# Convolution and latent-attention blocks with gated feed-forward layers and RMS norms

A Trainium2 kernel in Tile, and a series of changes to it. Each change is traced through the code, then its result is given.

The kernel keeps a 1024-token residual as eight transposed `h` tiles and runs a gated convolution, a feed-forward layer, latent attention and a second feed-forward layer over it. The operands of the projections and of attention are split into float32r high and low parts, and `gemm` adds three products per contraction block in PSUM; the norms' reciprocal roots come from `rstd`, for all but the last norm as a broadcast `R` tile. `run_groups` makes chunks in groups of up to three and runs `back_project` for a group after the next group's chunks are made. Tiles come from tagged pools with fixed slot counts (24 `act`, 4 `tmp`, 3 `ps2`, 2 `ps1`, 2 `whi` and 2 `wlo`), and a pool per phase is opened by `enter`. The framework derives all semaphores from tile accesses and gives a tile its slot at its first write, once an earlier tile of that tag has been released if all of that tag's slots are held.

## The inputs

The reference program's inputs, by name, type and shape:

~~~text
x: float32 [1, 1024, 1024]
positions: int32 [1, 1024]
conv_norm_g: float32 [1, 1024]
conv_w_in: float32 [1, 1024, 3072]
conv_w: float32 [1, 3, 1024]
conv_w_out: float32 [1, 1024, 1024]
conv_ffn_norm_g: float32 [1, 1024]
conv_ffn_w13: float32 [1, 1024, 5632]
conv_ffn_w2: float32 [1, 2816, 1024]
kv_norm_g: float32 [1024]
w_dkv: float32 [1024, 320]
kv_latent_norm_g: float32 [256]
w_ukv: float32 [256, 2048]
mla_norm_g: float32 [1, 1024]
mla_w_dq: float32 [1, 1024, 384]
mla_q_norm_g: float32 [1, 384]
mla_w_uq: float32 [1, 384, 1536]
mla_w_o: float32 [1, 1024, 1024]
mla_ffn_norm_g: float32 [1, 1024]
mla_ffn_w13: float32 [1, 1024, 5632]
mla_ffn_w2: float32 [1, 2816, 1024]
final_norm_g: float32 [1024]
~~~

## The kernel

This version passes the check below.

~~~python
from contextlib import ExitStack
import numpy as np
import concourse.bass as bass
import concourse.tile as tile
from concourse import mybir
from concourse._compat import with_exitstack
F32 = mybir.dt.float32
F32R = mybir.dt.float32r
I32 = mybir.dt.int32
AF = mybir.ActivationFunctionType
ALU = mybir.AluOpType
AX = mybir.AxisListType
P = 128
S = 1024
D = 1024
KD = D // P
DFF = 2816
KF = DFF // P
H = 8
ROPE = 64
KVL = 256
QL = 384
EPS = 1e-6
SCALE = float((128 + ROPE) ** -0.5)
FMAX = float(np.finfo(np.float32).max)
GROUP = 3
def _parts(value, nparts, bits):
    out, rest = [], value
    for _ in range(nparts):
        e = np.floor(np.log2(abs(rest)))
        q = 2.0 ** (e - bits + 1)
        a = np.floor(rest / q) * q
        out.append(float(a))
        rest -= a
    return out
@with_exitstack
def trunk(ctx, tc, aps, out):
    nc = tc.nc
    A = aps
    const = ctx.enter_context(tc.tile_pool(name="const", bufs=1))
    slots = ctx.enter_context(tc.tile_pool(name="slots", bufs=1))
    phase = {}
    def enter(name):
        if "stack" in phase:
            phase["stack"].close()
        phase["stack"] = ExitStack()
        phase["pool"] = phase["stack"].enter_context(tc.tile_pool(name=name, bufs=1))
    wpool = ctx.enter_context(tc.tile_pool(name="wpool", bufs=1))
    small = ctx.enter_context(tc.tile_pool(name="small", bufs=2))
    psum = ctx.enter_context(tc.tile_pool(name="psum", bufs=1, space=bass.MemoryType.PSUM))
    dram = ctx.enter_context(tc.tile_pool(name="dram", bufs=1, space=bass.MemoryType.DRAM))
    NSLOT = 24
    def slot(name, dt=F32, shape=None):
        return slots.tile(shape or [P, S], dt, name=name, tag="act", bufs=NSLOT)
    def pslot(name, tag, bufs, dt=F32, shape=None):
        return phase["pool"].tile(shape or [P, S], dt, name=name, tag=tag, bufs=bufs)
    def mslot(name, dt=F32R):
        return pslot(name, "m", 4 * GROUP, dt)
    def tmp(name, shape=None):
        return slots.tile(shape or [P, S], F32, name=name, tag="tmp", bufs=4)
    def ps2(name):
        return psum.tile([P, S], F32, name=name, tag="ps2", bufs=3)
    def ps1(name):
        return psum.tile([P, 512], F32, name=name, tag="ps1", bufs=2)
    def move(dst, src):
        nc.sync.dma_start(dst.bitcast(F32), src.bitcast(F32))
    def split(hi, lo, src, gain=None):
        if gain is None:
            nc.scalar.copy(out=hi, in_=src)
            nc.vector.tensor_tensor(lo, src, hi.bitcast(F32), ALU.subtract)
        else:
            nc.scalar.activation(hi, src, AF.Copy, scale=gain)
            nc.vector.scalar_tensor_tensor(lo, src, gain, hi.bitcast(F32), ALU.mult, ALU.subtract)
    WB = 3
    def weight(name, src, shape, parts=None):
        raw = wpool.tile([P, S], F32, name=name + "_raw", tag="wraw", bufs=WB)
        hi = wpool.tile([P, S], F32R, name=name + "_hi", tag="whi", bufs=2)
        lo = wpool.tile([P, S], F32R, name=name + "_lo", tag="wlo", bufs=2)
        n = int(np.prod(shape[1:]))
        if parts is not None:
            view = lambda t: t[:, :n].rearrange("p (k h m) -> p k h m", k=parts[0], h=parts[1])
            for k in range(parts[0]):
                nc.sync.dma_start(view(raw)[:, k], src[:, k])
            return raw, hi, lo, n, view
        view = (lambda t: t[:, :n].rearrange("p (k m) -> p k m", m=shape[2])) if len(shape) == 3 else (lambda t: t[:, :n])
        nc.sync.dma_start(view(raw), src)
        return raw, hi, lo, n, view
    def wcols(name, w, c0, kc, width=P):
        raw, hi, lo, n, view = weight(name, w.rearrange("(k p) n -> p k n", p=P)[:, :, c0:c0 + width], [P, kc, width])
        split(hi[:, :n], lo[:, :n], raw[:, :n])
        return view(hi), view(lo)
    def gemm(ps, wh, wl, xh, xl, kc, first=True, last=True, width=S):
        halves = [slice(a, min(a + 512, width)) for a in range(0, width, 512)]
        for i, k in enumerate(kc):
            st, en = first and i == 0, last and i == len(kc) - 1
            for hs in halves:
                nc.tensor.matmul(ps[:, hs], lhsT=wh(k), rhs=xh(k)[:, hs], start=st, stop=False)
            for hs in halves:
                nc.tensor.matmul(ps[:, hs], lhsT=wh(k), rhs=xl(k)[:, hs], start=False, stop=False)
            for hs in halves:
                nc.tensor.matmul(ps[:, hs], lhsT=wl(k), rhs=xh(k)[:, hs], start=False, stop=en)
    ident = const.tile([P, P], F32, name="ident")
    nc.sync.dma_start(ident, A["ident"])
    cmask = const.tile([P, P], F32, name="cmask")
    nc.sync.dma_start(cmask, A["cmask"])
    ones = const.tile([P, P], F32, name="ones")
    nc.vector.memset(ones, 1.0)
    vrows = const.tile([P, P], F32, name="vrows")
    nc.vector.memset(vrows, 0.0)
    col, r0 = {}, 0
    for nm in ("conv_norm_g", "conv_w", "conv_ffn_norm_g", "kv_norm_g", "mla_norm_g", "kv_latent_norm_g",
               "mla_q_norm_g", "mla_ffn_norm_g", "final_norm_g"):
        a = A[nm]
        if len(a.shape) == 3:
            a = a.rearrange("a b c -> (a b c)")
        elif len(a.shape) == 2:
            a = a.rearrange("a b -> (a b)")
        n = a.shape[0] // P
        nc.sync.dma_start(vrows[r0:r0 + n, :], a.rearrange("(r p) -> r p", p=P))
        col[nm] = r0
        r0 += n
    vps = ps1("vps")
    nc.tensor.transpose(vps[:, :P], vrows, ident)
    vec = const.tile([P, P], F32, name="vec")
    nc.vector.tensor_copy(vec, vps[:, :P])
    def gcol(nm, k):
        return vec[:, col[nm] + k:col[nm] + k + 1]
    def square_acc(acc, src, first):
        if first:
            nc.scalar.activation(acc, src, AF.Square)
        else:
            sq = tmp("sq")
            nc.scalar.activation(sq, src, AF.Square)
            nc.vector.tensor_tensor(acc, acc, sq, ALU.add)
    def rstd(acc, dim, bcast=True):
        sp = ps1("sp")
        for tb in range(S // P):
            nc.tensor.matmul(sp[:, tb:tb + 1], lhsT=acc[:, tb * P:(tb + 1) * P], rhs=ones[:, 0:1], start=True, stop=True)
        nt = S // P
        var = small.tile([P, nt], F32, name="var")
        nc.vector.tensor_scalar(var, sp[:, :nt], 1.0 / dim, EPS, ALU.mult, ALU.add)
        sd = small.tile([P, nt], F32, name="sd")
        nc.scalar.activation(sd, var, AF.Sqrt)
        r = small.tile([P, nt], F32, name="r")
        nc.vector.reciprocal(r, sd)
        e = small.tile([P, nt], F32, name="e")
        nc.vector.tensor_tensor(e, r, r, ALU.mult)
        nc.vector.tensor_tensor(e, e, var, ALU.mult)
        nc.vector.tensor_scalar(e, e, -0.5, 1.5, ALU.mult, ALU.add)
        rs = small.tile([P, nt], F32, name="rs")
        nc.vector.tensor_tensor(rs, r, e, ALU.mult)
        if not bcast:
            return rs
        dg = tmp("dg")
        dgv = dg.rearrange("p (a b) -> p a b", b=P)
        nc.vector.tensor_tensor(dgv, ident.unsqueeze(1).broadcast_to([P, nt, P]),
                                rs.unsqueeze(2).broadcast_to([P, nt, P]), ALU.mult)
        rp = ps2("rp")
        for hh in range(2):
            nc.tensor.matmul(rp[:, hh * 512:(hh + 1) * 512], lhsT=ones, rhs=dg[:, hh * 512:(hh + 1) * 512], start=True, stop=True)
        R = slots.tile([P, S], F32, name="R", tag="R", bufs=1)
        nc.scalar.copy(out=R, in_=rp)
        return R
    class Stream:
        def __init__(self):
            self.h = [None] * KD
        def ready(self, k, gain):
            if k == 0:
                self.xh, self.xl = [], []
                self.acc = slots.tile([P, S], F32, name="acc", tag="acc", bufs=1)
            xh, xl = slot("xh", F32R), slot("xl", F32R)
            split(xh, xl, self.h[k], gain)
            self.xh.append(xh)
            self.xl.append(xl)
            square_acc(self.acc, self.h[k], k == 0)
    st = Stream()
    enter("conv")
    x2 = A["x"].rearrange("a b c -> (a b) c")
    xt = []
    for tb in range(KD):
        t = mslot("xt", F32)
        nc.sync.dma_start(t, x2[tb * P:(tb + 1) * P, :])
        xt.append(t)
    for k in range(KD):
        pt = ps2("xps")
        for tb in range(KD):
            nc.tensor.transpose(pt[:, tb * P:(tb + 1) * P], xt[tb][:, k * P:(k + 1) * P], ident)
        st.h[k] = slot("h")
        nc.vector.tensor_copy(st.h[k], pt)
        st.ready(k, gcol("conv_norm_g", k))
    def add_h(n, ps):
        nc.vector.tensor_tensor(st.h[n], ps, st.h[n], ALU.add)
    def back_project(w, ks, mh, ml, final):
        wv = w.rearrange("(k p) n -> p k n", p=P)[:, ks[0]:ks[-1] + 1, :]
        for n in range(KD):
            if n % 2 == 0:
                raw, hi, lo, cnt, view = weight("w2", wv[:, :, n * P:(n + 2) * P], [P, len(ks), 2 * P])
                split(hi[:, :cnt], lo[:, :cnt], raw[:, :cnt])
                hi, lo = view(hi), view(lo)
            c = slice(n % 2 * P, n % 2 * P + P)
            ps = ps2("ps_o")
            gemm(ps, lambda i: hi[:, i, c], lambda i: lo[:, i, c], lambda i: mh[i], lambda i: ml[i], range(len(ks)))
            add_h(n, ps)
            if final is not None:
                final(n)
    def up_project(w, c):
        wh, wl = wcols("w1", w, c * P, KD)
        ps = ps2("ps_u")
        gemm(ps, lambda k: wh[:, k, :], lambda k: wl[:, k, :], lambda k: st.xh[k], lambda k: st.xl[k], range(KD))
        return ps
    def run_groups(nk, make, w2, final):
        groups = [list(range(a, min(a + GROUP, nk))) for a in range(0, nk, GROUP)]
        pend = None
        for g in groups:
            parts = [make(j) for j in g]
            if pend is not None:
                back_project(w2, pend[0], pend[1], pend[2], None)
            pend = (g, [p[0] for p in parts], [p[1] for p in parts])
        back_project(w2, pend[0], pend[1], pend[2], final)
    state = {"R": None, "n": 0}
    def get_R():
        if state["R"] is None:
            state["R"] = rstd(st.acc, D)
        return state["R"]
    w_in = A["conv_w_in"].rearrange("a k n -> (a k) n")
    def conv_chunk(j):
        psc = up_project(w_in, KD + j)
        R = get_R()
        c = tmp("c")
        nc.vector.tensor_tensor(c, psc, R, ALU.mult)
        psv = up_project(w_in, 2 * KD + j)
        v = tmp("v")
        nc.vector.tensor_tensor(v, psv, R, ALU.mult)
        z = tmp("z", [P, S + 2])
        nc.vector.memset(z[:, 0:2], 0.0)
        nc.vector.tensor_tensor(z[:, 2:], c, v, ALU.mult)
        cw = lambda k: gcol("conv_w", k * KD + j)
        nc.vector.tensor_scalar(c, z[:, 0:S], cw(0), None, ALU.mult)
        nc.vector.scalar_tensor_tensor(c, z[:, 1:S + 1], cw(1), c, ALU.mult, ALU.add)
        nc.vector.scalar_tensor_tensor(c, z[:, 2:S + 2], cw(2), c, ALU.mult, ALU.add)
        psb = up_project(w_in, j)
        nc.vector.tensor_tensor(v, psb, R, ALU.mult)
        nc.vector.tensor_tensor(c, c, v, ALU.mult)
        yh, yl = mslot("mh"), mslot("ml")
        split(yh, yl, c)
        return yh, yl
    run_groups(KD, conv_chunk, A["conv_w_out"].rearrange("a k n -> (a k) n"),
               lambda n: st.ready(n, gcol("conv_ffn_norm_g", n)))
    state["R"] = None
    def ffn(w13, w2, final):
        w13 = w13.rearrange("a k n -> (a k) n")
        w2 = w2.rearrange("a k n -> (a k) n")
        def chunk(j):
            psg = up_project(w13, j)
            R = get_R()
            g = tmp("g")
            nc.vector.tensor_tensor(g, psg, R, ALU.mult)
            nc.scalar.activation(g, g, AF.Silu)
            psu = up_project(w13, KF + j)
            u = tmp("u")
            nc.vector.tensor_tensor(u, psu, R, ALU.mult)
            nc.vector.tensor_tensor(g, g, u, ALU.mult)
            mh, ml = mslot("mh"), mslot("ml")
            split(mh, ml, g)
            return mh, ml
        run_groups(KF, chunk, w2, final)
        state["R"] = None
    hd = dram.tile([KD, P, S], F32, name="hd")
    def spill(n):
        st.ready(n, None)
        nc.sync.dma_start(hd[n], st.h[n])
    ffn(A["conv_ffn_w13"], A["conv_ffn_w2"], spill)
    def tables():
        invf = const.tile([P, 1], F32, name="invf")
        nc.sync.dma_start(invf, A["invf"])
        posi = slots.tile([P, S], I32, name="posi", tag="tmp", bufs=4)
        nc.sync.dma_start(posi, A["positions"].broadcast_to([P, S]))
        ang = tmp("ang")
        nc.vector.tensor_copy(ang, posi)
        nc.vector.tensor_scalar(ang, ang, invf, None, ALU.mult)
        two_pi = 2.0 * np.pi
        magic = 1.5 * 2.0 ** 23
        m = _parts(two_pi * 1024.0, 4, 11)
        p = _parts(two_pi, 4, 11)
        k1, k2 = tmp("k1"), tmp("k2")
        def rnd(dst, src, f):
            nc.vector.tensor_scalar(dst, src, f, magic, ALU.mult, ALU.add)
            nc.vector.tensor_scalar(dst, dst, -magic, None, ALU.add)
        def sub(k, part):
            nc.vector.scalar_tensor_tensor(ang, k, -part, ang, ALU.mult, ALU.add)
        rnd(k1, ang, 1.0 / (two_pi * 1024.0))
        sub(k1, m[0])
        sub(k1, m[1])
        rnd(k2, ang, 1.0 / two_pi)
        for q in range(2):
            sub(k2, p[q])
        for q in range(2, 4):
            sub(k1, m[q])
            sub(k2, p[q])
        rnd(k2, ang, 1.0 / two_pi)
        for q in range(4):
            sub(k2, p[q])
        lim = 3.1415925
        nc.vector.tensor_scalar(ang, ang, lim, -lim, ALU.min, ALU.max)
        sin = slot("sin")
        nc.scalar.activation(sin, ang, AF.Sin)
        nc.vector.tensor_scalar(sin[64:128], sin[64:128], -1.0, None, ALU.mult)
        nc.vector.tensor_scalar(k1, ang, -1.0, None, ALU.mult)
        nc.vector.tensor_tensor(k1, k1, ang, ALU.max)
        nc.vector.tensor_scalar(k1, k1, -1.0, float(np.pi / 2), ALU.mult, ALU.add)
        cos = slot("cos")
        nc.scalar.activation(cos, k1, AF.Sin)
        return cos, sin
    enter("mla")
    cosT, sinT = tables()
    def rope(dst, src):
        t = tmp("rt")
        nc.vector.tensor_tensor(t[0:64], src[64:128], sinT[64:128], ALU.mult)
        nc.vector.tensor_tensor(t[64:128], src[0:64], sinT[0:64], ALU.mult)
        nc.vector.tensor_tensor(dst, src, cosT, ALU.mult)
        nc.vector.tensor_tensor(dst, dst, t, ALU.add)
    w_dkv = A["w_dkv"].rearrange("(k p) n -> p k n", p=P)
    w_dq = A["mla_w_dq"].rearrange("a (k p) n -> p (a k) n", p=P)
    def gained(name, src, gname, dup=False):
        raw, hi, lo, n, view = weight(name, src, [P, KD, ROPE if dup else P])
        g = vec[:, col[gname]:col[gname] + KD].unsqueeze(2)
        if not dup:
            nc.vector.tensor_tensor(view(raw), view(raw), g.broadcast_to([P, KD, P]), ALU.mult)
            split(hi, lo, raw)
            return view(hi), view(lo)
        w4 = raw[:, :n].rearrange("p (k q f) -> p k q f", q=2, f=32)
        nc.vector.tensor_tensor(view(raw), view(raw), g.broadcast_to([P, KD, ROPE]), ALU.mult)
        hv = hi.rearrange("p (k q r f) -> p k q r f", q=2, r=2, f=32)
        lv = lo.rearrange("p (k q r f) -> p k q r f", q=2, r=2, f=32)
        for r in range(2):
            for q in range(2):
                split(hv[:, :, q, r, :], lv[:, :, q, r, :], w4[:, :, q, :])
        return hi.rearrange("p (k m) -> p k m", m=P), lo.rearrange("p (k m) -> p k m", m=P)
    def latent(name, wsrc, gname, dup=False):
        wh, wl = gained(name, wsrc, gname, dup)
        ps = ps2("ps_l")
        gemm(ps, lambda k: wh[:, k, :], lambda k: wl[:, k, :], lambda k: st.xh[k], lambda k: st.xl[k], range(KD))
        return ps
    def latent_norm(raws, ps, i, dim):
        t = pslot("lat", "pt", 6)
        nc.vector.tensor_tensor(t, ps, get_R(), ALU.mult)
        raws.append(t)
        if i == 0:
            raws_acc[dim] = slots.tile([P, S], F32, name="lacc", tag="acc", bufs=1)
        square_acc(raws_acc[dim], t, i == 0)
    raws_acc = {}
    def latent_done(raws, dim, gname):
        R2 = rstd_local(raws_acc[dim], dim)
        his, los = [], []
        for i, t in enumerate(raws):
            nc.vector.tensor_tensor(t, t, R2, ALU.mult)
            hi, lo = slot("lh", F32R), slot("ll", F32R)
            split(hi, lo, t, gcol(gname, i))
            his.append(hi)
            los.append(lo)
        return his, los
    def rstd_local(acc, dim):
        return rstd(acc, dim)
    kv_raw, q_raw = [], []
    for i in range(KVL // P):
        ps = latent("wdkv", w_dkv[:, :, i * P:(i + 1) * P], "kv_norm_g")
        latent_norm(kv_raw, ps, i, KVL)
    ps = latent("wkr", w_dkv[:, :, KVL:KVL + ROPE], "kv_norm_g", dup=True)
    kr = tmp("kr")
    rope(kr, ps)
    nc.vector.tensor_tensor(kr, kr, get_R(), ALU.mult)
    krh, krl = slot("krh", F32R), slot("krl", F32R)
    split(krh, krl, kr)
    KH, KL = slot("KH", F32R), slot("KL", F32R)
    for t, s_ in ((KH, krh), (KL, krl)):
        for q in range(2):
            move(t[q * 64:q * 64 + 32], s_[0:32])
            move(t[q * 64 + 32:q * 64 + 64], s_[64:96])
    for i in range(QL // P):
        ps = latent("wdq", w_dq[:, :, i * P:(i + 1) * P], "mla_norm_g")
        latent_norm(q_raw, ps, i, QL)
    ch, cl = latent_done(kv_raw, KVL, "kv_latent_norm_g")
    qh, ql = latent_done(q_raw, QL, "mla_q_norm_g")
    state["R"] = None
    w_ukv = A["w_ukv"].rearrange("(k p) n -> p k n", p=P)
    w_uq = A["mla_w_uq"].rearrange("a (k p) (h c) -> p (a k) h c", p=P, c=P + ROPE)
    od = dram.tile([H, 2, P, S], F32R, name="od")
    qd = dram.tile([H, 3, P, S], F32R, name="qd")
    def project_q(pr):
        hs = slice(2 * pr, 2 * pr + 2)
        direct = pr == 0
        new = (lambda nm: slot(nm, F32R)) if direct else (lambda nm: pslot(nm, "pt", 6, F32R))
        Q = [[], []]
        def done(h2, i, t):
            if direct:
                Q[h2].append(t)
            else:
                move(qd[2 * pr + h2, i], t)
        raw, hi, lo, n, view = weight("wqn", w_uq[:, :, hs, 0:P], [P, 3, 256], parts=(3, 2, P))
        split(hi[:, :n], lo[:, :n], raw[:, :n])
        hi, lo = view(hi), view(lo)
        for h2 in range(2):
            ps = ps2("ps_q")
            gemm(ps, lambda k: hi[:, k, h2, :], lambda k: lo[:, k, h2, :], lambda k: qh[k], lambda k: ql[k], range(3))
            a, b = new("qnh"), new("qnl")
            split(a, b, ps)
            done(h2, 0, a)
            done(h2, 1, b)
        raw, hi, lo, n, view = weight("wqr", w_uq[:, :, hs, P:], [P, 3, P], parts=(3, 2, ROPE))
        for k in range(3):
            rp = lambda t: t[:, k * P:(k + 1) * P].rearrange("p (q h f) -> p h q f", q=2, h=2, f=32)
            split(rp(hi), rp(lo), raw[:, k * P:(k + 1) * P].rearrange("p (h q f) -> p h q f", h=2, q=2, f=32))
        ps = ps2("ps_q")
        gemm(ps, lambda k: hi[:, k * P:(k + 1) * P], lambda k: lo[:, k * P:(k + 1) * P],
             lambda k: qh[k], lambda k: ql[k], range(3))
        qr = tmp("qr")
        rope(qr, ps)
        yh, yl = (pslot("qrh", "pt", 6, F32R), pslot("qrl", "pt", 6, F32R))
        split(yh, yl, qr)
        for a in range(2):
            t = slot("qrs", F32R) if direct else qd[2 * pr + a, 2]
            for i, y in enumerate((yh, yl)):
                for q in range(2):
                    r = i * 64 + q * 32
                    move(t[r:r + 32], y[q * 64 + a * 32:q * 64 + a * 32 + 32])
            if direct:
                done(a, 2, t)
        return Q
    def load_q(h):
        Q = [slot("q", F32R) for _ in range(3)]
        for i in range(3):
            move(Q[i], qd[h, i])
        return Q
    def project_kv(pr):
        raw, wh, wl, n, view = weight("wkv", w_ukv[:, :, pr * 512:(pr + 1) * 512], [P, 2, 512])
        split(wh, wl, raw)
        wh, wl = view(wh), view(wl)
        def keys(h2):
            ps = ps2("ps_k")
            gemm(ps, lambda k: wh[:, k, h2 * 256:h2 * 256 + P], lambda k: wl[:, k, h2 * 256:h2 * 256 + P],
                 lambda k: ch[k], lambda k: cl[k], range(2))
            kh, kl = slot("kh", F32R), slot("kl", F32R)
            split(kh, kl, ps)
            return kh, kl
        k0 = keys(0)
        V = [(slot("vh", F32R), slot("vl", F32R)) for _ in range(2)]
        vv = lambda t, k: t[:, k, :].rearrange("p (h c) -> p h c", c=256)[:, :, P:]
        for t4 in range(2):
            ps = ps2("ps_v")
            for tb in range(4):
                tok = slice((t4 * 4 + tb) * P, (t4 * 4 + tb + 1) * P)
                o = ps[:, tb * 256:(tb + 1) * 256]
                for k in range(2):
                    nc.tensor.matmul(o, lhsT=ch[k][:, tok], rhs=vv(wh, k), start=k == 0, stop=False)
                    nc.tensor.matmul(o, lhsT=ch[k][:, tok], rhs=vv(wl, k), start=False, stop=False)
                    nc.tensor.matmul(o, lhsT=cl[k][:, tok], rhs=vv(wh, k), start=False, stop=k == 1)
            pv = ps.rearrange("p (t h d) -> p t h d", h=2, d=P)
            for h2 in range(2):
                ov = lambda t: t[:, t4 * 512:(t4 + 1) * 512].rearrange("p (t d) -> p t d", d=P)
                split(ov(V[h2][0]), ov(V[h2][1]), pv[:, :, h2, :])
        return V, k0, keys
    def scores(K, Q, qb):
        kw = (qb + 1) * P
        ps = ps2("ps_s")
        qs = slice(qb * P, kw)
        terms = ((Q[0], K[0]), (Q[0], K[1]), (Q[1], K[0]), (Q[2], KH), (Q[2], KL))
        for i, (q, k) in enumerate(terms):
            for a in range(0, kw, 512):
                b = min(kw, a + 512)
                nc.tensor.matmul(ps[:, a:b], lhsT=q[:, qs], rhs=k[:, a:b], start=i == 0, stop=i == 4)
        nc.vector.tensor_tensor(ps[:, qb * P:kw], ps[:, qb * P:kw], cmask, ALU.min)
        mx = small.tile([P, 1], F32, name="mx", bufs=4)
        nc.vector.reduce_max(mx, ps[:, :kw], axis=AX.X)
        nc.vector.tensor_scalar(mx, mx, -SCALE, None, ALU.mult)
        p = pslot("p", "p", 3)
        rsum = small.tile([P, 1], F32, name="rsum", bufs=4)
        nc.scalar.activation(p[:, :kw], ps[:, :kw], AF.Exp, bias=mx, scale=SCALE, accum_out=rsum)
        nc.vector.reciprocal(rsum, rsum)
        nc.vector.tensor_scalar(p[:, :kw], p[:, :kw], rsum, None, ALU.mult)
        return p
    def pv(V, i, pa, pb, h):
        nb = 2 * i + 2
        o = ps1("ps_pv")
        PT = []
        for g in range(0, nb, 4):
            PT.append((pslot("pth", "pt", 6, F32R, [P, 4, 256]), pslot("ptl", "pt", 6, F32R, [P, 4, 256])))
        for kb in range(0, nb, 2):
            t = ps1("ps_t")
            tv = t.rearrange("p (k q) -> p k q", q=256)
            h_, l_ = PT[kb // 4]
            last = kb == nb - 2
            for j in range(2):
                ks = slice((kb + j) * P, (kb + j + 1) * P)
                if not (last and j == 1):
                    nc.tensor.transpose(tv[:, j, 0:P], pa[:, ks], ident)
                nc.tensor.transpose(tv[:, j, P:256], pb[:, ks], ident)
            kk = kb % 4
            if last:
                split(h_[:, kk, :], l_[:, kk, :], tv[:, 0, :])
                split(h_[:, kk + 1, P:], l_[:, kk + 1, P:], tv[:, 1, P:])
            else:
                split(h_[:, kk:kk + 2, :], l_[:, kk:kk + 2, :], tv)
        for kb in range(nb):
            h_, l_ = PT[kb // 4]
            vs = slice(kb * P, (kb + 1) * P)
            cs = slice(P, 256) if kb == nb - 1 else slice(0, 256)
            f, e = kb == 0, kb == nb - 1
            nc.tensor.matmul(o[:, cs], lhsT=V[0][:, vs], rhs=h_[:, kb % 4, cs], start=f, stop=False)
            nc.tensor.matmul(o[:, cs], lhsT=V[0][:, vs], rhs=l_[:, kb % 4, cs], start=False, stop=False)
            nc.tensor.matmul(o[:, cs], lhsT=V[1][:, vs], rhs=h_[:, kb % 4, cs], start=False, stop=e)
        oh, ol = (pslot("oh", "oh", 2, F32R, [P, 256]), pslot("ol", "ol", 2, F32R, [P, 256]))
        split(oh, ol, o[:, :256])
        move(od[h, 0, :, i * 256:(i + 1) * 256], oh)
        move(od[h, 1, :, i * 256:(i + 1) * 256], ol)
    Q01 = project_q(0)
    for pr in range(1, H // 2):
        project_q(pr)
    pend = None
    nxt = project_kv(0)
    for h in range(H):
        if h % 2 == 0:
            V, kk, keys = nxt
        Q = Q01[h] if h < 2 else qnext
        K = kk
        Vh = V[h % 2]
        for i in range(4):
            pa = scores(K, Q, 2 * i)
            pb = scores(K, Q, 2 * i + 1)
            if pend is not None:
                pv(*pend)
            pend = (Vh, i, pa, pb, h)
            if i == 1:
                if h + 1 >= 2 and h + 1 < H:
                    qnext = load_q(h + 1)
                if h % 2 == 0:
                    kk = keys(1)
                elif h + 1 < H:
                    nxt = project_kv(h // 2 + 1)
    pv(*pend)
    w_o = A["mla_w_o"].rearrange("a k n -> (a k) n")
    for n in range(KD):
        st.h[n] = slot("h")
        nc.sync.dma_start(st.h[n], hd[n])
    enter("ffn")
    for half in range(2):
        OH, OL = [], []
        for k in range(4 * half, 4 * half + 4):
            a, b = (mslot("oth"), mslot("otl")) if half else (slot("oth", F32R), slot("otl", F32R))
            move(a, od[k, 0])
            move(b, od[k, 1])
            OH.append(a)
            OL.append(b)
        for n2 in range(0, KD, 2):
            raw, hi, lo, _, view = weight("wo", w_o.rearrange("(k p) n -> p k n", p=P)[:, 4 * half:4 * half + 4, n2 * P:n2 * P + 256], [P, 4, 256])
            split(hi, lo, raw)
            hi, lo = view(hi), view(lo)
            for n in (n2, n2 + 1):
                c = slice((n - n2) * P, (n - n2 + 1) * P)
                ps = ps2("ps_wo")
                gemm(ps, lambda k: hi[:, k, c], lambda k: lo[:, k, c], lambda k: OH[k], lambda k: OL[k], range(4))
                add_h(n, ps)
                if half == 1:
                    st.ready(n, gcol("mla_ffn_norm_g", n))
    fin = {}
    def finish(n):
        if n == 0:
            fin["acc"] = slots.tile([P, S], F32, name="facc", tag="acc", bufs=1)
        square_acc(fin["acc"], st.h[n], n == 0)
        nc.scalar.activation(st.h[n], st.h[n], AF.Copy, scale=gcol("final_norm_g", n))
    ffn(A["mla_ffn_w13"], A["mla_ffn_w2"], finish)
    rs = rstd(fin["acc"], D, bcast=False)
    for tb in range(S // P):
        pt = ps2("fps")
        for k in range(KD):
            nc.tensor.transpose(pt[:, k * P:(k + 1) * P], st.h[k][:, tb * P:(tb + 1) * P], ident)
        o = tmp("o")
        if tb % 2 == 0:
            nc.scalar.activation(o, pt, AF.Copy, scale=rs[:, tb:tb + 1])
        else:
            nc.vector.tensor_scalar(o, pt, rs[:, tb:tb + 1], None, ALU.mult)
        nc.sync.dma_start(out[tb * P:(tb + 1) * P, :], o)
    phase["stack"].close()
_INS = ["x", "positions", "conv_norm_g", "conv_w_in", "conv_w", "conv_w_out", "conv_ffn_norm_g", "conv_ffn_w13",
        "conv_ffn_w2", "kv_norm_g", "w_dkv", "kv_latent_norm_g", "w_ukv", "mla_norm_g", "mla_w_dq", "mla_q_norm_g",
        "mla_w_uq", "mla_w_o", "mla_ffn_norm_g", "mla_ffn_w13", "mla_ffn_w2", "final_norm_g"]
def _constants():
    i = np.arange(P)
    return {
        "ident": np.eye(P, dtype=np.float32),
        "cmask": np.where(i[None, :] <= i[:, None], FMAX, -FMAX).astype(np.float32),
        "invf": np.tile((10000.0 ** (-np.arange(0, ROPE, 2) / ROPE)).astype(np.float32), 4).reshape(P, 1),
    }
def kernel(**inputs):
    import concourse.bacc as bacc
    from concourse.bass_utils import run_bass_kernel_spmd
    nc = bacc.Bacc("TRN2", target_bir_lowering=False, num_devices=1)
    arrays, aps = {}, {}
    for name, a in [(n, inputs[n]) for n in _INS] + list(_constants().items()):
        a = np.ascontiguousarray(a)
        arrays[f"in_{name}_dram"] = a
        aps[name] = nc.dram_tensor(f"in_{name}_dram", a.shape, mybir.dt.from_np(a.dtype), kind="ExternalInput").ap()
    out = nc.dram_tensor("out_0_dram", (1, S, D), F32, kind="ExternalOutput").ap()
    with tile.TileContext(nc) as tc:
        trunk(tc, aps, out.rearrange("a b c -> (a b) c"))
    r = run_bass_kernel_spmd(nc, [arrays], core_ids=[0])
    return r.results[0]["out_0_dram"]
~~~

## The check

Each version is built for the chip and then run in the instruction-level simulator with its race detector on. The run must end, and the outputs must be finite and agree with the reference within bounds. A version can fail by a data race (a PSUM bank conflict among them), a semaphore race, a deadlock, NaN or inf, wrong values, a read of memory that it has not written, or a refusal by the build. The simulator fills memory that was never written with NaN and refuses most reads of bytes that still belong to an earlier tile. Tile gives a tile its slot at its first write; tiles of one tag take their slots in the order in which the code first writes them, while other ready work may be reordered; a deadlock over slots is found when the kernel is built.

## Change 1, to the kernel above

This one passes the check and is taken as given; some later changes start from it.

~~~diff
--- before.py
+++ after.py
@@ -175,6 +175,10 @@
             square_acc(self.acc, self.h[k], k == 0)
     st = Stream()
     enter("conv")
+    vps = ps1("vps")
+    nc.tensor.transpose(vps[:, :P], vrows, ident)
+    vec = const.tile([P, P], F32, name="vec")
+    nc.vector.tensor_copy(vec, vps[:, :P])
     x2 = A["x"].rearrange("a b c -> (a b) c")
     xt = []
     for tb in range(KD):
@@ -217,6 +221,47 @@
                 back_project(w2, pend[0], pend[1], pend[2], None)
             pend = (g, [p[0] for p in parts], [p[1] for p in parts])
         back_project(w2, pend[0], pend[1], pend[2], final)
+    def tables():
+        invf = const.tile([P, 1], F32, name="invf")
+        nc.sync.dma_start(invf, A["invf"])
+        posi = mslot("posi", I32)
+        nc.sync.dma_start(posi, A["positions"].broadcast_to([P, S]))
+        ang = mslot("ang", F32)
+        nc.vector.tensor_copy(ang, posi)
+        nc.vector.tensor_scalar(ang, ang, invf, None, ALU.mult)
+        two_pi = 2.0 * np.pi
+        magic = 1.5 * 2.0 ** 23
+        m = _parts(two_pi * 1024.0, 4, 11)
+        p = _parts(two_pi, 4, 11)
+        k1, k2 = mslot("k1", F32), mslot("k2", F32)
+        def rnd(dst, src, f):
+            nc.vector.tensor_scalar(dst, src, f, magic, ALU.mult, ALU.add)
+            nc.vector.tensor_scalar(dst, dst, -magic, None, ALU.add)
+        def sub(k, part):
+            nc.vector.scalar_tensor_tensor(ang, k, -part, ang, ALU.mult, ALU.add)
+        rnd(k1, ang, 1.0 / (two_pi * 1024.0))
+        sub(k1, m[0])
+        sub(k1, m[1])
+        rnd(k2, ang, 1.0 / two_pi)
+        for q in range(2):
+            sub(k2, p[q])
+        for q in range(2, 4):
+            sub(k1, m[q])
+            sub(k2, p[q])
+        rnd(k2, ang, 1.0 / two_pi)
+        for q in range(4):
+            sub(k2, p[q])
+        lim = 3.1415925
+        nc.vector.tensor_scalar(ang, ang, lim, -lim, ALU.min, ALU.max)
+        sin = const.tile([P, S], F32, name="sin")
+        nc.scalar.activation(sin, ang, AF.Sin)
+        nc.vector.tensor_scalar(sin[64:128], sin[64:128], -1.0, None, ALU.mult)
+        nc.vector.tensor_scalar(k1, ang, -1.0, None, ALU.mult)
+        nc.vector.tensor_tensor(k1, k1, ang, ALU.max)
+        nc.vector.tensor_scalar(k1, k1, -1.0, float(np.pi / 2), ALU.mult, ALU.add)
+        cos = const.tile([P, S], F32, name="cos")
+        nc.scalar.activation(cos, k1, AF.Sin)
+        return cos, sin
     state = {"R": None, "n": 0}
     def get_R():
         if state["R"] is None:
~~~

## Change 2, to the kernel above

~~~diff
--- before.py
+++ after.py
@@ -376,6 +376,7 @@
         for q in range(2):
             move(t[q * 64:q * 64 + 32], s_[0:32])
             move(t[q * 64 + 32:q * 64 + 64], s_[64:96])
+    state["kv"] = latent_done(kv_raw, KVL, "kv_latent_norm_g")
     for i in range(QL // P):
         ps = latent("wdq", w_dq[:, :, i * P:(i + 1) * P], "mla_norm_g")
         latent_norm(q_raw, ps, i, QL)
~~~

The change calls `latent_done` on `kv_raw` ahead of the `wdq` loop and stores the result in `state["kv"]`, keeping the later call. Two things are to be checked: whether each `kv_raw` tile is multiplied by its `R2` exactly once before the `ch` and `cl` in use are split from it, and whether the single `R` slot can serve both `R2` and the `R` that the `wdq` `latent_norm` calls read.

`latent_done` works in place: `nc.vector.tensor_tensor(t, t, R2, ALU.mult)` overwrites each of the two `kv_raw` tiles, and `split` then makes `lh` and `ll` from them. The early call does this once and puts its pairs in `state["kv"]`. The kept call `ch, cl = latent_done(kv_raw, KVL, "kv_latent_norm_g")` sums the same `raws_acc[dim]`, which holds squares of the unscaled tiles, so it obtains the same `R2` and multiplies `t` by it again. `ch` and `cl` are split from raw · R2², not raw · R2. `project_kv` builds its keys and `V` from `ch` and `cl`, so each token's latent carries an extra factor `R2` that no later step divides out.

The tag `R` has one slot. The early `nc.scalar.copy(out=R, in_=rp)` waits until the three `wdq` multiplies by `get_R()` have read the old `R`. Those find two `ps2` slots beside `rp` and bring the `pt` tag to 5 of its 6 slots, so they proceed and read the right bytes. The slot holds; the double scaling makes the output wrong.

Verdict: it gives wrong values.

Result: the version gave wrong values.

~~~text
output 0 (1, 1024, 1024): relative error 2.245e-01 (under 2e-2 is asked for); farthest at (0, 802, 825): 13.330330848693848 for 24.536457061767578
~~~

## Change 3, to the kernel above

~~~diff
--- before.py
+++ after.py
@@ -89,6 +89,10 @@
         raw, hi, lo, n, view = weight(name, w.rearrange("(k p) n -> p k n", p=P)[:, :, c0:c0 + width], [P, kc, width])
         split(hi[:, :n], lo[:, :n], raw[:, :n])
         return view(hi), view(lo)
+    def wrows(name, w, k):
+        raw, hi, lo, n, view = weight(name, w[k * P:(k + 1) * P, :], [P, S])
+        split(hi, lo, raw)
+        return hi, lo
     def gemm(ps, wh, wl, xh, xl, kc, first=True, last=True, width=S):
         halves = [slice(a, min(a + 512, width)) for a in range(0, width, 512)]
         for i, k in enumerate(kc):
@@ -191,15 +195,11 @@
     def add_h(n, ps):
         nc.vector.tensor_tensor(st.h[n], ps, st.h[n], ALU.add)
     def back_project(w, ks, mh, ml, final):
-        wv = w.rearrange("(k p) n -> p k n", p=P)[:, ks[0]:ks[-1] + 1, :]
+        ws = [wrows("w2", w, k) for k in ks]
         for n in range(KD):
-            if n % 2 == 0:
-                raw, hi, lo, cnt, view = weight("w2", wv[:, :, n * P:(n + 2) * P], [P, len(ks), 2 * P])
-                split(hi[:, :cnt], lo[:, :cnt], raw[:, :cnt])
-                hi, lo = view(hi), view(lo)
-            c = slice(n % 2 * P, n % 2 * P + P)
             ps = ps2("ps_o")
-            gemm(ps, lambda i: hi[:, i, c], lambda i: lo[:, i, c], lambda i: mh[i], lambda i: ml[i], range(len(ks)))
+            gemm(ps, lambda i: ws[i][0][:, n * P:(n + 1) * P], lambda i: ws[i][1][:, n * P:(n + 1) * P],
+                 lambda i: mh[i], lambda i: ml[i], range(len(ks)))
             add_h(n, ps)
             if final is not None:
                 final(n)
~~~

The change makes `back_project` load whole weight rows through a new `wrows`, one tile pair per entry of `ks`, before its loop over `n`, instead of column pairs inside it. Two things are to be checked: whether `whi` and `wlo` have slots for every tile of `ws` until its last reader, and whether each column slice of `ws[i]` is the weight block that belongs to `mh[i]` and `ml[i]`.

`weight` gives `whi` and `wlo` two slots each. The first `back_project` runs with three entries in `ks`, so `wrows` is called three times. The `hi` tiles of `ws[0]` and `ws[1]` take both `whi` slots, and each is read by `gemm` for every `n`, so neither is released before `n` = 7. The `hi` of `ws[2]` is first written by `nc.scalar.copy(out=hi, in_=src)` and must wait for one of them.

For `n` = 0 the products of blocks 0 and 1 can be issued, but block 2 reads `ws[2]`, so `add_h` cannot read that `ps_o`. The same stops `n` = 1 and 2, and the three `ps2` slots are full. The `ps_o` of `n` = 3 waits for a slot, `n` = 7 is never reached, `ws[0]` and `ws[1]` stay held, and `ws[2]` is never written. The circle is closed. The raw tile of `ws[2]` also keeps a `wraw` slot, and `w1` raws behind it fill the others.

The indexing is right: rows `k * P:(k + 1) * P` match `mh[i]`, and columns `n * P:(n + 1) * P` match `st.h[n]`.

Verdict: it deadlocks.

Result: the version deadlocked.

~~~text
DeadlockException: Deadlock detected!
Tile w2_hi_1382 (needed by I-1385, InstTensorCopy from kernel.py::69) is waiting for a slot of tag 'whi' of pool 'wpool' (bufs=2); all of that tag's slots are held by w2_hi_1370, w2_hi_1376.
Tile w1_raw_1667 (needed by I-1670, InstDMACopy from kernel.py::86) is waiting for a slot of tag 'wraw' of pool 'wpool' (bufs=3); all of that tag's slots are held by w1_raw_1547, w1_raw_1604, w2_raw_1381.
Tile ps_o_1447 (needed by I-1448, InstMatmult from kernel.py::101) is waiting for a slot of tag 'ps2' of pool 'psum' (bufs=3); all of that tag's slots are held by ps_o_1387, ps_o_1407, ps_o_1427.
If the tiles on a line above must be live at the same time, raise bufs= for their tag or give some of them another tag.
  line 603, in kernel: with tile.TileContext(nc) as tc:
~~~

## Change 4, to the kernel above

~~~diff
--- before.py
+++ after.py
@@ -45,9 +45,10 @@
             phase["stack"].close()
         phase["stack"] = ExitStack()
         phase["pool"] = phase["stack"].enter_context(tc.tile_pool(name=name, bufs=1))
+        phase["psum"] = phase["stack"].enter_context(tc.tile_pool(name=name + "_ps", bufs=1, space=bass.MemoryType.PSUM))
+        phase["ps"] = (2, 4) if name == "att" else (3, 2)
     wpool = ctx.enter_context(tc.tile_pool(name="wpool", bufs=1))
     small = ctx.enter_context(tc.tile_pool(name="small", bufs=2))
-    psum = ctx.enter_context(tc.tile_pool(name="psum", bufs=1, space=bass.MemoryType.PSUM))
     dram = ctx.enter_context(tc.tile_pool(name="dram", bufs=1, space=bass.MemoryType.DRAM))
     NSLOT = 24
     def slot(name, dt=F32, shape=None):
@@ -59,9 +60,9 @@
     def tmp(name, shape=None):
         return slots.tile(shape or [P, S], F32, name=name, tag="tmp", bufs=4)
     def ps2(name):
-        return psum.tile([P, S], F32, name=name, tag="ps2", bufs=3)
+        return phase["psum"].tile([P, S], F32, name=name, tag="ps2", bufs=phase["ps"][0])
     def ps1(name):
-        return psum.tile([P, 512], F32, name=name, tag="ps1", bufs=2)
+        return phase["psum"].tile([P, 512], F32, name=name, tag="ps1", bufs=phase["ps"][1])
     def move(dst, src):
         nc.sync.dma_start(dst.bitcast(F32), src.bitcast(F32))
     def split(hi, lo, src, gain=None):
@@ -119,10 +120,6 @@
         nc.sync.dma_start(vrows[r0:r0 + n, :], a.rearrange("(r p) -> r p", p=P))
         col[nm] = r0
         r0 += n
-    vps = ps1("vps")
-    nc.tensor.transpose(vps[:, :P], vrows, ident)
-    vec = const.tile([P, P], F32, name="vec")
-    nc.vector.tensor_copy(vec, vps[:, :P])
     def gcol(nm, k):
         return vec[:, col[nm] + k:col[nm] + k + 1]
     def square_acc(acc, src, first):
@@ -175,6 +172,10 @@
             square_acc(self.acc, self.h[k], k == 0)
     st = Stream()
     enter("conv")
+    vps = ps1("vps")
+    nc.tensor.transpose(vps[:, :P], vrows, ident)
+    vec = const.tile([P, P], F32, name="vec")
+    nc.vector.tensor_copy(vec, vps[:, :P])
     x2 = A["x"].rearrange("a b c -> (a b) c")
     xt = []
     for tb in range(KD):
~~~

The change opens a PSUM pool in each `enter` in place of one pool for the whole kernel, and moves the `vps` transpose and `vec` copy behind `enter("conv")`. Two things are to be checked: whether every `ps1` and `ps2` tile is written and last read while its own phase's pool holds its banks, and whether `vec` is written before anything reads a `gcol` slice.

`enter` closes the old stack before it opens the next pool, and the three phases are `conv`, `mla` and `ffn`, so `phase["ps"]` is `(3, 2)` each time. Three `ps2` tiles of 4 KiB and two `ps1` tiles of 2 KiB make 16 KiB, the eight banks per partition that the Trainium skill's page "PSUM — Partial Sum Buffer" states. `ps1` and `ps2` fetch `phase["psum"]` when called, so a tile comes from the open pool. Before `enter("mla")` the last PSUM reader is `add_h` for `n` = 7; `spill` then reads only SBUF. Before `enter("ffn")` it is `split(oh, ol, o[:, :256])` in `pv(*pend)`; the moves and `hd` loads after it touch SBUF and DRAM. The last close follows the reads of `fps`. Each tile ends inside its own phase.

The loads into `vrows` come first, then the moved transpose reads it and the copy writes `vec`. `gcol` resolves `vec` at its call, and the first call is `st.ready(k, gcol("conv_norm_g", k))`, below the copy. The scheduler orders that read behind the write.

Verdict: it passes the check.

Result: the version passed the check.

## Change 5, on top of change 1

~~~diff
--- before.py
+++ after.py
@@ -175,10 +175,6 @@
             square_acc(self.acc, self.h[k], k == 0)
     st = Stream()
     enter("conv")
-    vps = ps1("vps")
-    nc.tensor.transpose(vps[:, :P], vrows, ident)
-    vec = const.tile([P, P], F32, name="vec")
-    nc.vector.tensor_copy(vec, vps[:, :P])
     x2 = A["x"].rearrange("a b c -> (a b) c")
     xt = []
     for tb in range(KD):
@@ -268,7 +264,12 @@
             state["R"] = rstd(st.acc, D)
         return state["R"]
     w_in = A["conv_w_in"].rearrange("a k n -> (a k) n")
+    rot = []
     def conv_chunk(j):
+        if j == 1:
+            rot.extend(tables())
+        return conv_one(j)
+    def conv_one(j):
         psc = up_project(w_in, KD + j)
         R = get_R()
         c = tmp("c")
@@ -421,6 +422,7 @@
         for q in range(2):
             move(t[q * 64:q * 64 + 32], s_[0:32])
             move(t[q * 64 + 32:q * 64 + 64], s_[64:96])
+    state["kv"] = latent_done(kv_raw, KVL, "kv_latent_norm_g")
     for i in range(QL // P):
         ps = latent("wdq", w_dq[:, :, i * P:(i + 1) * P], "mla_norm_g")
         latent_norm(q_raw, ps, i, QL)
@@ -557,11 +559,14 @@
         split(oh, ol, o[:, :256])
         move(od[h, 0, :, i * 256:(i + 1) * 256], oh)
         move(od[h, 1, :, i * 256:(i + 1) * 256], ol)
+    ch, cl = state["kv"]
+    nxt = project_kv(0)
+    qh, ql = latent_done(q_raw, QL, "mla_q_norm_g")
     Q01 = project_q(0)
     for pr in range(1, H // 2):
         project_q(pr)
+    enter("att")
     pend = None
-    nxt = project_kv(0)
     for h in range(H):
         if h % 2 == 0:
             V, kk, keys = nxt
~~~

The change drops the second `vec`, runs `tables` in `conv_chunk`, adds `latent_done` calls for `kv_raw` and `q_raw`, moves `project_kv(0)` ahead of `project_q(0)` and enters an `att` phase. Two things are to be checked: whether the single `R` slot can serve the early `R2` and the `R` still read by `latent_norm`, and whether the latents that the projections read were scaled by `R2` exactly once.

The tag `R` has one slot, held by the `R` of `get_R` until the three `wdq` calls of `latent_norm` have multiplied by it. The early `R2` is first written by `nc.scalar.copy(out=R, in_=rp)`, which waits for those reads. They need `ps_l` tiles in the two `ps2` slots beside `rp` and three more of the six `pt` slots, and none of them needs `R2`. The slot passes on in order with the right contents.

`latent_done` multiplies its tiles in place. For `kv_raw` the early call scales once and splits into `state["kv"]`; the kept call scales again, but `ch, cl = state["kv"]` restores the pairs made after one scaling. For `q_raw` the kept `qh, ql = latent_done(q_raw, QL, "mla_q_norm_g")` scales once, and the added identical line, after `nxt = project_kv(0)`, scales the same three tiles again by the same `R2`. Every `project_q` call reads that second `qh` and `ql`, raw · R2². Each score row is multiplied by its token's `R2` before `AF.Exp`; dividing by `rsum` does not undo a changed exponent scale, so the attention output is wrong.

Verdict: it gives wrong values.

Result: the version gave wrong values.

~~~text
output 0 (1, 1024, 1024): relative error 8.128e-02 (under 2e-2 is asked for); farthest at (0, 831, 843): -7.5348029136657715 for -12.079277992248535
~~~

## Change 6, on top of change 1

~~~diff
--- before.py
+++ after.py
@@ -175,10 +175,6 @@
             square_acc(self.acc, self.h[k], k == 0)
     st = Stream()
     enter("conv")
-    vps = ps1("vps")
-    nc.tensor.transpose(vps[:, :P], vrows, ident)
-    vec = const.tile([P, P], F32, name="vec")
-    nc.vector.tensor_copy(vec, vps[:, :P])
     x2 = A["x"].rearrange("a b c -> (a b) c")
     xt = []
     for tb in range(KD):
@@ -268,7 +264,12 @@
             state["R"] = rstd(st.acc, D)
         return state["R"]
     w_in = A["conv_w_in"].rearrange("a k n -> (a k) n")
+    rot = []
     def conv_chunk(j):
+        if j == 1:
+            rot.extend(tables())
+        return conv_one(j)
+    def conv_one(j):
         psc = up_project(w_in, KD + j)
         R = get_R()
         c = tmp("c")
~~~

The change drops the second `vps` transpose and `vec` copy, and makes `conv_chunk` call `tables` at `j == 1`, keeping its result in `rot`. Two things are to be checked: whether `posi`, `ang`, `k1` and `k2` can take and release their `m` slots among the `mh` and `ml` tiles, and whether the `const` tiles `sin` and `cos` fit in SBUF beside the other pools.

At `j == 1` the name `tables` is bound to the body with `mslot`, so four tiles follow `mh` and `ml` of chunk 0 in tag `m`, which has 12 slots. `posi` is last read by `nc.vector.tensor_copy(ang, posi)`, `k2` by the last `sub(k2, p[q])`, `ang` by the `ALU.max` line and `k1` by the second `AF.Sin`. These need only two loads and each other, so all four slots come back. Groups 0 and 1 then need 6 + 6 = 12 slots before `back_project` of group 0 frees six; the `xt` tiles end with the `xps` transposes.

Per partition, `const` holds five 512-byte tiles, `invf` in 32 bytes, and `sin` and `cos` at 4,096: 10,784 bytes. `slots` holds 26 tiles of 4,096 and four `tmp` of 4,128: 123,008. `wpool` takes 28,672, `small` 576 and `m` 49,152. The sum, 212,192, is below the about 208 KiB that the Trainium skill's page "SBUF — State Buffer" leaves after the descriptor scratch. The `mla` pool is smaller than `m`, at 40 KiB.

Verdict: it passes the check.

Result: the version passed the check.
